# A change to a kernel

A Trainium2 kernel in raw Bass. Each change is traced through the code before it is run; then its result is given, and at the end why.

## The inputs

From the reference program:

~~~python
D_MODEL = 1024
BATCH = 1
SEQ = 512
DEPTH = 1
CHUNK = 64
Q_BLOCK = 128
PLE_DIM = 256
D_MIX = D_MODEL
D_ATTN = D_MIX // 2
D_CONV = D_MIX - D_ATTN
N_HEADS_A = 4
HEAD_DIM_V = D_ATTN // N_HEADS_A
HEAD_DIM_QK = HEAD_DIM_V // 2
CONV_WIDTH = 3
N_IN_PARTS = 8
D_IN = 4 * D_ATTN + 4 * D_CONV
EPS = 1e-6
SUBLN_EPS = 1e-5
DEPTH_2 = 2
N_A_LAYERS = DEPTH_2 // 2
N_B_LAYERS = DEPTH_2 - N_A_LAYERS
CHUNK_2 = 128
A_WIDTH = 2 * D_MODEL
A_GROUPS = 8
A_GROUP_CH = A_WIDTH // A_GROUPS
HEAD_DIM = 64
N_Q_HEADS = D_MODEL // HEAD_DIM
N_KV_HEADS = 4
Q_PER_KV = N_Q_HEADS // N_KV_HEADS
B_WIDTH = N_Q_HEADS * HEAD_DIM
KV_WIDTH = N_KV_HEADS * HEAD_DIM
WINDOW = 128
BLOCK = 128
_drawn_inputs = setup_inputs
def setup_inputs(seed=0):
    out = dict(first_inputs(seed))
    for name, value in second_inputs(seed + 1).items():
        if name != "x":
            out[name + "_2"] = value
    return out
def setup_inputs(seed=0):
    import zlib
    import numpy as np
    out = dict(_drawn_inputs(seed))
    spreads = {}
    factors = {'lambda_k1': 2.773,
     'lambda_q2': 2.922,
     'subln_gain': 13.305,
     'post_norm_gain': 8.912,
     'ple_norm_gain': 17.183,
     'a_ln_g_2': 17.826,
     'a_ln_b_2': 42.163,
     'a_b_s_2': 4.994,
     'a_pre_g_2': 2.682,
     'a_post_g_2': 4.545,
     'kv_norm_g_2': 3.906,
     'b_sinks_2': 30.096,
     'b_pre_g_2': 4.098,
     'b_post_g_2': 17.644}
    for name, (base, spread) in spreads.items():
        noise = np.random.default_rng([zlib.crc32(name.encode()), seed]).standard_normal(out[name].shape)
        drawn = base * np.exp(spread * noise) if base else spread * noise
        out[name] = __import__('jax').numpy.asarray(drawn.astype(out[name].dtype))
    for name, factor in factors.items():
        out[name] = (out[name] * factor).astype(out[name].dtype)
    return out
~~~

## The kernel

This version passes the check below. Parts that the changes do not touch are left out, as marked.

~~~python
import math
from contextlib import ExitStack
from itertools import count
import concourse.bass as bass
from concourse import mybir
P = 128
S = 512
T = S // P
D = 1024
KD = D // P
HALF = 512
NH1, DV1, DQK1 = 4, 128, 64
# ... lines 13 to 23 left out
RAW = UNIT // 2
def weight_units():
# ... lines 26 to 28 left out
    for stage, n in (("q", 0), ("k", 1)):
# ... lines 30 to 32 left out
        for stage, n in (("c", 5), ("u", 6), ("b", 4), ("zc", 7)):
# ... lines 34 to 36 left out
    u += [("gate", 2 * c + kh, "T", "w_ple_gate", 4 * kh, 512 * c) for c in range(2) for kh in range(2)]
    u += [("v4", q, "S", "a_w_in_2", 0, AW + 1024 * (q // 7)) for q in range(14)]
    for half in range(2):
        for j in range(4 * half, 4 * half + 4):
            u += [("z4", j, "F", "a_w_in_2", 0, 2 * AW + 256 * j), ("u4", j, "F", "a_w_in_2", 0, 256 * j)]
        u += [(f"a{half}", 2 * c + kh, "T", "a_w_out_2", 8 * half + 4 * kh, 512 * c)
              for c in range(2) for kh in range(2)]
    u += [("v5", 0, "F", "w_v_2", 0, 0), ("k5", 0, "F", "w_k_2", 0, 0)]
    for stage, j in (("q5", 0), ("q5", 1), ("z5", 0), ("q5", 2), ("z5", 1), ("q5", 3), ("z5", 2), ("z5", 3)):
        u += [(stage, j, "F", "b_w_in_2", 0, 1024 * (stage == "z5") + 256 * j)]
    u += [("f", 2 * c + kh, "T", "b_w_out_2", 4 * kh, 512 * c) for kh in range(2) for c in range(2)]
    return u
UNITS = weight_units()
SLOTTED = [n for n, u in enumerate(UNITS) if u[0] != "v5"]
SLOT = {n: k % 2 for k, n in enumerate(SLOTTED)}
# ... lines 52 to 57 stand in the diff
LOADS7 = (("11", 0), ("21", 1), ("12", 2), ("22", 2), ("12", 0), ("22", 1), ("22", 0), ("21", 0))
ADDED7 = {3: (6, 7), 4: (8, 9), 6: (8, 9), 7: (8, 9)}
OPERAND7 = (0, 1, 4, 3, 6, 5, 7)
def landings():
    seen, at = [0] * 10, {}
    for n, (s, j, kind, *_) in enumerate(UNITS):
        if kind != "S":
            for h in range(2):
                seen[(2 * WHOLE[n] + h) % 4] += 16
                at[n, h] = seen[(2 * WHOLE[n] + h) % 4]
        elif j % 7 == 0:
            for k, (_, r) in enumerate(LOADS7):
                for h in range(2):
                    room = ADDED7.get(k, ROOM[ROOMS[s, j // 7][r]])[h]
                    seen[room] += 16
                    at[s, j // 7, k, h] = seen[room]
    return at
LANDED = landings()
# ... lines 76 to 93 left out
def tensor_order():
# ... lines 95 to 109 left out
    o += [("Th", "wo", 0, 0, t) for t in range(T)] + [("tr", "p", 0, k) for k in range(2)]
# ... lines 111 to 113 left out
    for t in range(T):
        o += [("ple", t, c) for c in range(2)]
        if t:
            o += [("tr", "x1", t - 1, j) for j in range(2)]
    o += [("T", "gate", 0, 0, 0)] + [("tr", "x1", 3, j) for j in range(2)]
    o += [("T", "gate", 0, 0, t) for t in range(1, T)] + [("wt", j) for j in range(2)]
    o += [("T", "gate", 0, 1, t) for t in range(2)] + [("rw", j) for j in range(2)]
# ... lines 121 to 128 stand in the diff
            o += [("F", s, 2 * j + f) for s in ("z4", "u4") for f in range(2)]
            o += [("s4", 2 * j + f) for f in range(2)]
        o += [("T", f"a{half}", c, kh, t) for c in range(2 - half) for kh in range(2) for t in range(T)]
    o += [("T", "a1", 1, 0, t) for t in (0, 1, 2)] + [("T", "a1", 1, 1, t) for t in (0, 1)] + [("T", "a1", 1, 0, 3)]
    o += [("Th", "a1", 1, 1, 2)] + turn("n", 0) + [("T", "a1", 1, 1, 2), ("Th", "a1", 1, 1, 3)]
    o += turn("n", 1) + [("T", "a1", 1, 1, 3)]
    o += [("v5", 0), ("v5", 1), ("Fa", "k5", 0)] + turn("n", 2) + [("Fa", "k5", 1)] + turn("n", 3)
    o += [("v5", 2), ("v5", 3)] + [("F", "k5", f) for f in range(2)] + [("F", "q5", f) for f in range(2)]
# ... lines 137 to 150 left out
BLOCK = {b: n + 1 for n, b in enumerate(ORDER)}
def bank_of(b):
    kind = b[0]
    if kind == "tr":
        name, t, j = b[1:]
        return {"x": (2 * t + j) % 4, "p": 4 + j, "x1": t + 4 * j, "h": (2 * t + j) % 4,
                "n": (2 * t + j) % 4}[name]
    if kind in ("F", "Fa", "Fk"):
        s, f = b[1:]
        if s in ("z4", "u4"):
            return 4 * (f // 2 % 2) + f % 2 + 2 * (s == "u4")
        if s == "k5":
            return 6 + f
        if s in ("q5", "z5"):
            return ([("q5", 0), ("q5", 1)] + JOBS2).index((s, f)) % 3
        return [x[1:] for x in ORDER if x[0] == "F"].index((s, f)) % 4
    if kind in ("T", "Th"):
        s, c, _, t = b[1:]
        if s == "f":
            return BANKS_F[c][t]
        return t + 4 * (1 if s == "v" else c % 2)
    if kind == "S":
        s, q, r = b[1:]
        return r + BANK7[q % 7]
    if kind == "s4":
        return 4 * (b[1] // 2 % 2) + b[1] % 2
    return {"sc": lambda i, m: 4 + m, "tw": lambda i: 6, "pv": lambda i: 7, "ta": lambda h: 4,
            "ple": lambda t, c: t + 4 * c, "wt": lambda j: 4 + j, "rw": lambda j: 6 + j,
            "v5": lambda t: 4 + t % 2, "s5": lambda s, m: 4 + m, "t5": lambda s, kt: 6 + kt,
            "o5": lambda s: 3}[kind](*b[1:])
# ... lines 181 to 192 left out
def previous_in_bank():
    last, before = {}, {}
    for b in ORDER:
        bank = bank_of(b)
# ... lines 197 to 201 left out
def program(nc, x, p, pre_norm_gain, w_in, lambda_q1, lambda_k1, lambda_q2, lambda_k2, subln_gain,
# ... lines 203 to 211 left out
    with ctx:
        sb = lambda name, shape, dt=f32: ctx.enter_context(nc.sbuf_tensor(name, shape, dt))
        sem = lambda name: ctx.enter_context(nc.semaphore(name))
        raw = sb("raw", [P, 4, RAW])
# ... lines 216 to 225 left out
        with nc.sbuf_tensor("parts", [P, 4, AW], f32r) as parts:
# ... lines 227 to 262 left out
        psum = [ctx.enter_context(nc.psum_tensor(f"bank{b}", [P, HALF], f32)) for b in range(8)]
# ... lines 264 to 277 left out
        v5 = lambda t, part: parts[:, t, D + 256 * part:D + 256 * (part + 1)]
        khi = lambda g: parts[:, g, D + 512:D + 1024]
        klo = lambda g: rests[:, g + 2 * (g // 2), :]
        q5 = lambda f, m: parts[:, 2 * (f // 2 % 2) + f % 2, m * HALF:(m + 1) * HALF]
        bias2 = lambda g: (smA if g % 2 == 0 else smB)[:, :].rearrange("p (h k) -> p h k", h=4)
        dist2 = smC[:, 0:256]
# ... lines 284 to 291 stand in the diff
        room7 = lambda s, g, r, h: (lambda n: raw[:, n, :] if n < 4 else gain[:, n - 3, :])(ROOM[ROOMS[s, g][r]][h])
        out_v4 = lambda t, c: big[:, t, c * HALF:(c + 1) * HALF]
        hT = lambda j: big[:, :, D + j * HALF:D + (j + 1) * HALF]
        s7 = lambda act, i: act[:, 2 * i:2 * i + 2, :].rearrange("p a (b c) -> p (a b) c", b=2)
        def quarter7(s, g, nth, h):
            _, _, _, name, _, c0 = UNITS[UNIT_NO[s, 7 * g]]
            quarter, r = LOADS7[nth]
# ... lines 299 to 301 left out
            return room7(s, g, r, h).rearrange("p (k c) -> p k c", k=2), src, raw_in[ADDED7.get(nth, ROOM[ROOMS[s, g][r]])[h]]
        def of_product(s, q, h):
            n = UNIT_NO[s, q]
            w = slice(h * RAW, (h + 1) * RAW)
            return room7(s, q // 7, LOADS7[OPERAND7[q % 7]][1], h), whi[:, SLOT[n], w], wlo[:, SLOT[n], w]
        ACTS = {"x": (actA_hi, actA_lo), "p": (actA_hi, actA_lo), "x1": (actA_hi, actA_lo),
# ... lines 308 to 315 left out
        raw_in = [sem(f"raw_in{n}") for n in range(6)] + [sem(f"{n}_added{h}") for n in ("t3", "t") for h in range(2)]
        small_in, gain_in = sem("small_in"), [sem(f"gain_in{g}") for g in range(3)]
        p_in, ws_in, bs_in, stored = sem("p_in"), sem("ws_in"), sem("bs_in"), sem("stored")
        dve_scaled, w_scaled, w_hi, w_lo = sem("dve_scaled"), sem("w_scaled"), sem("w_hi"), sem("w_lo")
        pe_block = sem("pe_block")
# ... lines 321 to 326 left out
        hi = {n: sem(f"hi_{n}") for n in ("x", "p", "x1", "h", "n", "conv", "attn", "y4", "y5")}
        lo = {n: sem(f"lo_{n}") for n in hi}
# ... lines 329 to 341 left out
                                                      sem("attn_normed"), sem("attn_out"))
        post_scaled, x1_ready, e_copied, e_normed = (sem("post_scaled"), sem("x1_ready"),
                                                     sem("e_copied"), sem("e_normed"))
# ... lines 345 to 351 stand in the diff
        part_copied, part_added, a_gained, h3_ready = (sem("part_copied"), sem("part_added"),
                                                       sem("a_gained"), sem("h3_ready"))
        v5_hi, v5_lo, k5_hi, k5_lo, q5_hi, q5_lo = (sem("v5_hi"), sem("v5_lo"), sem("k5_hi"), sem("k5_lo"), sem("q5_hi"),
# ... lines 355 to 402 left out
        def last_block(n):
            s, j, kind = UNITS[n][:3]
            if kind == "P":
                return BLOCK["ple", T - 1, 1]
            if s == "v5":
                return BLOCK["v5", T - 1]
            if kind == "F":
                return BLOCK["F", s, 2 * j + 1]
            if kind == "S":
                return BLOCK["S", s, j, 1]
            return max(BLOCK["T", s, j // 2, j % 2, t] for t in range(T))
        block = ctx.enter_context(nc.Block())
        @block.sync
        def _(sp):
            def load_half(n):
                s, j, kind, name, k0, c0 = UNITS[n // 2]
                r = 2 * WHOLE[n // 2] + n % 2
                if s == "z4" and j == 0:
# ... lines 421 to 428 stand in the diff
                dst = raw[:, r % 4, :].rearrange("p (k c) -> p k c", k=tiles)
                sp.dma_start(dst, src).then_inc(raw_in[r % 4], 16)
            def load7(s, g, nth, h):
# ... lines 432 to 438 stand in the diff
                sp.wait_ge(x1_ready, T)
                sp.wait_ge(e_normed, T)
                for h in range(2):
                    load7("v4", 0, 2, h)
                for h in range(2):
                    sp.wait_ge(w_lo, before + 1 + h)
                    load7("v4", 0, 1, h)
                for h in range(2):
                    sp.wait_ge(w7_lo, 2 * 1 + h + 1)
                    load7("v4", 0, 5, h)
                for h in range(2):
                    sp.wait_ge(w7_lo, 2 * 3 + h + 1)
                    load7("v4", 1, 0, h)
                for h in range(2):
                    sp.wait_ge(w7_lo, 2 * 5 + h + 1)
                    load7("v4", 1, 1, h)
                for h in range(2):
                    sp.wait_ge(w7_lo, 2 * 6 + h + 1)
                    load7("v4", 1, 2, h)
                for h in range(2):
                    sp.wait_ge(w7_lo, 2 * 8 + h + 1)
                    load7("v4", 1, 5, h)
            spread = lambda row, n: row.to_broadcast([P, n])
            def x_load(t):
                sp.dma_start(resid[:, t], x[0, t * P:(t + 1) * P, :]).then_inc(x_in[t], 16)
            x_load(0)
            sp.dma_start(gain[:, 0], spread(pre_norm_gain[0:1, :], D)).then_inc(gain_in[0], 16)
# ... lines 466 to 472 left out
            for n, v in enumerate((lambda_q1, lambda_k1, lambda_q2, lambda_k2)):
                sp.dma_start(lamv[:, n], spread(v[0:1, :], DQK1)).then_inc(small_in, 16)
            sp.dma_start(sinks[:, :], spread(b_sinks_2[0:1, :], NQ)).then_inc(small_in, 16)
            with nc.allow_non_contiguous_dma(reason="columns of gains, a few KB"):
                sp.dma_start(subg[:, 0:1], subln_gain[0].rearrange("(p a) -> p a", a=1)).then_inc(small_in, 16)
                for j in range(3):
                    sp.dma_start(convc[:, j], conv_w[0, j].rearrange("(f p) -> p f", p=P)).then_inc(small_in, 16)
                for dst, src in ((lng, a_ln_g_2[0]), (lnb, a_ln_b_2[0]), (kvg, kv_norm_g_2), (bg, b_pre_g_2[0])):
                    sp.dma_start(dst[:, :], src.rearrange("(f p) -> p f", p=P)).then_inc(small_in, 16)
            def p_load():
                sp.wait_ge(base_step, 1)
                sp.dma_start(ptok[:, :].rearrange("p (t c) -> p t c", t=T),
                             p[0, 0].rearrange("(t p) c -> p t c", p=P)).then_inc(p_in, 16)
            def gain_loads():
                sp.wait_ge(pe_block, BLOCK["sc", 15, 1])
                sp.dma_start(gain[:, 1], spread(post_norm_gain[0:1, :], D)).then_inc(gain_in[1], 16)
                sp.dma_start(gain[:, 2], spread(ple_norm_gain[0:1, :], D)).then_inc(gain_in[2], 16)
                sp.dma_start(gain[:, 0], spread(a_pre_g_2[0:1, :], D)).then_inc(gain_in[0], 16)
            def ws_load():
                sp.wait_ge(conv_out, 4)
                sp.dma_start(wsr.rearrange("t (g s) -> t g s", g=NG),
                             a_w_s_2[0].rearrange("g t s -> t g s")).then_inc(ws_in, 16)
            def bs_load():
                sp.wait_ge(pe_block, BLOCK["tr", "p", 0, 1])
                sp.dma_start(bsB[:, :], spread(a_b_s_2[0:1].rearrange("a g t -> a (g t)"), NG * P))\
                  .then_inc(bs_in, 16)
            def apost_load():
                sp.wait_ge(w7_lo, 2 * 13 + 2)
                sp.dma_start(gain[:, 2], spread(a_post_g_2[0:1, :], D)).then_inc(gain_in[2], 16)
            def bpost_load():
                sp.wait_ge(w7_lo, 2 * 13 + 1)
                sp.dma_start(gain[:, 1], spread(b_post_g_2[0:1, :], D)).then_inc(gain_in[1], 16)
# ... lines 505 to 512 left out
            for t in range(T):
                for c in range(2):
                    half = slice(c * HALF, (c + 1) * HALF)
                    sp.wait_ge(out_ready, 2 * t + c + 1)
                    sp.dma_start(out[0, t * P:(t + 1) * P, half], resid[:, t, half]).then_inc(stored, 16)
            sp.wait_ge(stored, 2 * 16 * T)
        @block.gpsimd
        def _(pool):
# ... lines 521 to 528 left out
            def root(name, t, width):
                n = NORMS[name]
                nth = next(roots)
# ... lines 532 to 539 left out
                pool.wait_ge(ms_ready, nth)
# ... lines 541 to 549 left out
            def split_half(n):
                u = n // 2
                s, kind = UNITS[u][0], UNITS[u][2]
                nth = 2 * WHOLE[u] + n % 2
                src = raw[:, nth % 4, :]
                pool.wait_ge(raw_in[nth % 4], LANDED[u, n % 2])
                by_dve = 0 <= n - 2 * UNIT_NO["v5", 0] < 8
                if by_dve:
                    pool.wait_ge(dve_scaled, 4 * (n - 2 * UNIT_NO["v5", 0] + 1))
# ... lines 559 to 566 left out
                if u in SLOT_BEFORE:
                    pool.wait_ge(pe_block, last_block(SLOT_BEFORE[u]))
                if s == "v5":
# ... lines 570 to 572 left out
                for i in range(2):
                    H, _ = halves_of(u, 2 * (n % 2) + i)
                    pool.tensor_scalar(H, src[:, i * HALF:(i + 1) * HALF], 1.0, 1.0,
                                       ALU.mult, ALU.mult).then_inc(w_hi, 1)
                for f in after.get(n - 0.5, ()):
# ... lines 578 to 584 stand in the diff
                pool.wait_ge(ws_in, 16)
                w = wsr.rearrange("t (g s) -> t g s", g=NG)
                pool.affine_select(out=w, in_=w, compare_op=ALU.is_ge, fill=0.0, base=0,
                                   pattern=[[0, NG], [-1, P]], channel_multiplier=1).then_inc(ws_masked, 1)
            def make_dist():
                pool.wait_ge(pe_block, BLOCK["v5", T - 1])
# ... lines 591 to 601 left out
            after = {}
            at = lambda s, j, h: 2 * UNIT_NO[s, j] + h
            for h in range(NH1):
                after[2 * (UNIT_NO["za", 0] + 2 * h + 3) + 1] = [lambda h=h: root_attn(h)]
            after[0] = [lambda: root("x", 1, D), lambda: root("x", 2, D)]
            after[1] = [lambda: root("x", 3, D)]
            after[at("ple", 0, 0)] = [lambda: root("m1", 0, D)]
            after[at("ple", 0, 1)] = [lambda t=t: root("m1", t, D) for t in range(1, T)]
            after[at("gate", 1, 0)] = [lambda t=t: root("e", t, D) for t in range(T)]
            after[at("gate", 0, 1)] = [mask_ws]
            def add_load(g, nth):
                q = {4: 0, 6: 2, 7: 4}.get(nth)
                for h in range(2):
                    dst, src, landed = quarter7("v4", g, nth, h)
                    if q is None:
                        pool.wait_ge(quarter7("v4", g, 2, h)[2], LANDED["v4", g, 2, h])
                    else:
                        pool.wait_ge(w7_lo, 14 * g + 2 * q + h + 1)
# ... lines 620 to 626 stand in the diff
            after[at("v5", 0, 1) - 0.5] = [lambda: root("h3", 0, D), lambda: root("a", 1, D)]
            after[at("v5", 0, 1)] = [lambda: root("h3", 1, D)]
# ... lines 629 to 635 stand in the diff
                    f()
            for t in range(T):
                root("f", t, D)
        @block.scalar
        def _(act):
# ... lines 641 to 649 left out
            def turned(name, t, j):
                b = ("tr", name, t, j)
                act.wait_ge(pe_block, BLOCK[b])
                bank = psum[bank_of(b)][:, :]
# ... lines 654 to 661 stand in the diff
                act.wait_ge(x_in[t], 16)
                for c in range(2):
                    square("x", t, c, resid[:, t, c * HALF:(c + 1) * HALF])
# ... lines 665 to 674 left out
            for t in range(T):
                b = ("T", "v", 0, 1, t)
                act.wait_ge(pe_block, BLOCK[b])
                A(tile(vtok, t), psum[bank_of(b)][:, :], ACT.Copy).then_inc(v_copied, 1)
# ... lines 679 to 684 left out
            for f in range(4):
                act.wait_ge(pe_block, BLOCK["F", "k", f])
                for m in range(2):
                    for half in range(2):
                        A(k1(f, m)[half * DQK1:(half + 1) * DQK1, :],
                          psum[bank_of(("F", "k", f))][m * DQK1:(m + 1) * DQK1, :], ACT.Copy).then_inc(k1_hi, 1)
            def job_out(i):
# ... lines 692 to 698 left out
                if s == "c":
# ... lines 700 to 702 left out
                    A(gcv[:, f % 2, 2:2 + S], bank, ACT.Copy).then_inc(c_copied, 1)
# ... lines 704 to 708 left out
            def conv_hi(i):
                s, f = JOBS1[i]
                if s == "zc":
                    act.wait_ge(conv_out, f + 1)
                    A(actB_hi[:, 4 + f, :], acc[:, f % 2, :], ACT.Copy).then_inc(hi["conv"], 1)
            for i in range(SLOTS1 + 2):
# ... lines 715 to 718 left out
                if 1 <= i < 17:
# ... lines 720 to 723 left out
                    A(wgtT1[:, 0:n], psum[bank_of(b)][:, 0:n], ACT.Copy).then_inc(wt_copied, 1)
                if 2 <= i < 18:
# ... lines 726 to 730 left out
                    if qt == 3:
                        A(tile(qT, h), psum[7][:, :], ACT.Copy).then_inc(attn_copied, 1)
# ... lines 733 to 739 left out
                if i >= 7 and i % 4 == 3:
                    h = i // 4 - 1
                    act.wait_ge(attn_out, h + 1)
                    A(actB_hi[:, h, :], tile(kT, h), ACT.Copy).then_inc(hi["attn"], 1)
# ... lines 744 to 751 left out
            def ple_out(t):
                for c in range(2):
                    b = ("ple", t, c)
                    act.wait_ge(pe_block, BLOCK[b])
                    A(e_sb(t)[:, c * HALF:(c + 1) * HALF], psum[bank_of(b)][:, :], ACT.Copy).then_inc(e_copied, 1)
# ... lines 757 to 764 left out
            for j in range(2):
                act.wait_ge(pe_block, BLOCK["wt", j])
                A(wcT[:, j * HALF:(j + 1) * HALF], psum[bank_of(("wt", j))][:, :], ACT.Copy).then_inc(wct_copied, 1)
            for j in range(2):
                act.wait_ge(pe_block, BLOCK["rw", j])
                A(rwB[:, j * HALF:(j + 1) * HALF], psum[bank_of(("rw", j))][:, :], ACT.Copy).then_inc(rw_copied, 1)
            def gate_out(c, t):
                n = 4 * c + t
                act.wait_ge(pe_block, BLOCK["T", "gate", c, 1, t])
# ... lines 774 to 786 left out
            def turned_h(t):
                for j in range(2):
                    turned("h", t, j)
            def hi_v4(q):
                g, m = divmod(q, 7)
                act.wait_ge(pe_block, last_block(SLOT_BEFORE[UNIT_NO["v4", q]]))
                for h in range(2):
                    src, H, _ = of_product("v4", q, h)
                    act.wait_ge(quarter7("v4", g, OPERAND7[m], h)[2], LANDED["v4", g, OPERAND7[m], h])
                    A(H, src, ACT.Copy).then_inc(w7_hi, 1)
            def sum_hi(i):
                act.wait_ge(s7_made, i + 1)
                A(s7(actA_hi, i), hT(1 - (i == 1))[:, :, S // 2:S], ACT.Copy).then_inc(s7_hi, 1)
            def keep_v4(q, r):
                act.wait_ge(pe_block, BLOCK["S", "v4", q, r])
                A(out_v4(2 + r, 2 * (q // 7)), psum[bank_of(("S", "v4", q, r))][:, :], ACT.Copy).then_inc(x7_kept, 1)
            def gelu_v4(g, t, c, nth):
# ... lines 804 to 809 stand in the diff
            square_x2(0)
            gate_out(1, 2)
            square_x2(1)
            turned_h(0)
# ... lines 814 to 831 stand in the diff
                    for r in range(2):
                        gelu_v4(0, 2 + r, 1, 9 + r)
                if q == 8:
                    for r in range(2):
                        gelu_v4(0, r, 1, 11 + r)
                    for r in range(2):
                        gelu_v4(0, 2 + r, 0, 13 + r)
# ... lines 839 to 844 stand in the diff
                gelu_v4(1, r, 1, 11 + r)
            for r in range(2):
                gelu_v4(1, 2 + r, 0, 13 + r)
# ... lines 848 to 855 left out
            def z4_out(f):
                act.wait_ge(pe_block, BLOCK["F", "z4", f])
                act.wait_ge(z4_gated, f) if f else act.wait_ge(gate_mult, 8)
                A(th[:, :], psum[bank_of(("F", "z4", f))][:, :], ACT.Tanh, scale=0.5).then_inc(z4_tanh, 1)
# ... lines 860 to 872 left out
            for half in range(2):
                for j in range(4 * half, 4 * half + 4):
# ... lines 875 to 878 left out
                    for f in (2 * j, 2 * j + 1):
                        act.wait_ge(y4_made, f + 1)
                        A(actA_hi[:, f % KD, :], acc[:, f % 2, :], ACT.Copy).then_inc(hi["y4"], 1)
                if half == 0:
                    for c in range(2):
                        for t in range(T):
                            act.wait_ge(pe_block, BLOCK["T", "a0", c, 1, t])
                            A(part_(t, c), psum[t + 4 * c][:, :], ACT.Copy).then_inc(part_copied, 1)
            def k5_out(j):
                act.wait_ge(pe_block, BLOCK["F", "k5", j])
                bank = psum[bank_of(("F", "k5", j))]
                for g in range(2):
                    for half in range(2):
                        A(khi(2 * j + g)[half * DH:(half + 1) * DH, :], bank[g * DH:(g + 1) * DH, :],
                          ACT.Copy).then_inc(k5_hi, 1)
# ... lines 894 to 904 left out
            def v5_out(t):
                act.wait_ge(pe_block, BLOCK["v5", t])
                A(v5(t, 0), psum[bank_of(("v5", t))][:, 0:256], ACT.Copy).then_inc(v5_hi, 1)
# ... lines 908 to 930 left out
            for i in range(SLOTS2 + 1):
                if 1 <= i < 17:
                    k0 = 0 if STEPS2[i - 1][1] else P
                    act.wait_ge(rec5, i)
                    for h in (2, 3):
                        pr = prob2(i - 1)[:, h, k0:256]
                        A(pr, pr, ACT.Copy, scale=rr[:, h:h + 1]).then_inc(prob5_act, 1)
# ... lines 938 to 944 left out
                for kt in ((0, 1) if STEPS2[i - 2][1] else (1,)) if 2 <= i < 18 else ():
                    b = ("t5", i - 2, kt)
                    act.wait_ge(pe_block, BLOCK[b])
                    A(pThi(kt), psum[bank_of(b)][:, :], ACT.Copy).then_inc(pt_hi[kt], 1)
# ... lines 949 to 965 left out
                for f in (f for f in MEET2 if MEET2[f] == i):
                    act.wait_ge(y5_made, f + 1)
                    A(actA_hi[:, f, :], acc[:, f % 2, :], ACT.Copy).then_inc(hi["y5"], 1)
# ... lines 969 to 974 left out
        def _(dve):
            V = nc.vector
            def rest(name, t, j):
                b = ("tr", name, t, j)
                n = 2 * t + j if name != "p" else j
                dve.wait_ge(hi[name], n + 1)
                bank = psum[bank_of(b)][:, :]
                H, L = ACTS[name]
                if name == "p":
                    V.tensor_tensor(L[:, j, :], bank, H[:, j, :].bitcast(f32), ALU.subtract).then_inc(lo[name], 1)
                else:
                    at = (slice(None), slice(4 * j, 4 * j + 4), slice(t * P, (t + 1) * P))
                    V.tensor_tensor(L[at], bank.rearrange("p (k c) -> p k c", k=4), H[at].bitcast(f32),
                                    ALU.subtract).then_inc(lo[name], 1)
            def normed(name, norm, t, g, turn):
                dve.wait_ge(rstd_ready[norm], t + 1)
                if t >= 2:
                    dve.wait_ge(pe_block, BLOCK["tr", turn, t - 2, 1])
                r = rstd[:, NORMS[norm], t:t + 1]
                if g is None:
                    ins = V.tensor_scalar(tok[:, t % 2], resid[:, t], r, None, ALU.mult)
                else:
                    ins = V.scalar_tensor_tensor(tok[:, t % 2], resid[:, t], r, gain[:, g], ALU.mult, ALU.mult)
                ins.then_inc(tok_ready[turn], 1)
# ... lines 999 to 1020 left out
            V.tensor_tensor(lams[:, 4:5], lams[:, 3:4], lams[:, 2:3], ALU.subtract).then_inc(lam_step, 1)
# ... lines 1022 to 1030 left out
            for f in range(NH1):
                for m in range(2):
# ... lines 1033 to 1035 left out
                    V.scalar_tensor_tensor(q1(f, m)[other, :], psum[bank_of(("F", "q", f))][own, :], DQK1 ** -0.5,
                                           q1(f, m)[own, :].bitcast(f32), ALU.mult, ALU.subtract).then_inc(q1_lo, 1)
            for f in range(NH1):
                for m in range(2):
                    own = slice(m * DQK1, (m + 1) * DQK1)
                    dve.wait_ge(k1_hi, 4 * f + 2 * m + 2)
                    for half in range(2):
                        V.tensor_tensor(k1_rest(f, m)[half * DQK1:(half + 1) * DQK1, :],
                                        psum[bank_of(("F", "k", f))][own, :], k1(f, m)[own, :].bitcast(f32),
                                        ALU.subtract).then_inc(k1_lo, 1)
            def job_in(i):
# ... lines 1047 to 1053 left out
                if s == "u":
                    dve.wait_ge(c_copied, f + 1)
                    dve.wait_ge(pe_block, BLOCK["F", s, f])
                    V.tensor_tensor(g0[:, 2:2 + S], bank, g0[:, 2:2 + S], ALU.mult).then_inc(g_made, 1)
                if s == "b":
# ... lines 1059 to 1061 left out
                    if f >= 2:
                        dve.wait_ge(lo["conv"], f - 1)
                    V.tensor_scalar(a, g0[:, 0:S], convc[:, 0, f:f + 1], None, ALU.mult).then_inc(taps, 1)
# ... lines 1065 to 1079 left out
            def conv_lo(i):
                s, f = JOBS1[i]
                if s == "zc":
                    dve.wait_ge(hi["conv"], f + 1)
                    V.tensor_tensor(actB_lo[:, 4 + f, :], acc[:, f % 2, :], actB_hi[:, 4 + f, :].bitcast(f32),
                                    ALU.subtract).then_inc(lo["conv"], 1)
# ... lines 1086 to 1112 left out
            for i in range(SLOTS1 + 2):
# ... lines 1114 to 1134 left out
                if i >= 7 and i % 4 == 3:
                    h = i // 4 - 1
                    dve.wait_ge(hi["attn"], h + 1)
                    V.tensor_tensor(actB_lo[:, h, :], tile(kT, h), actB_hi[:, h, :].bitcast(f32),
                                    ALU.subtract).then_inc(lo["attn"], 1)
# ... lines 1140 to 1180 left out
            def rest_h(t):
                for j in range(2):
                    rest("h", t, j)
            def lo_v4(q):
                for h in range(2):
                    src, H, L = of_product("v4", q, h)
                    dve.wait_ge(w7_hi, 2 * q + h + 1)
                    V.tensor_tensor(L, src, H.bitcast(f32), ALU.subtract).then_inc(w7_lo, 1)
            def act_sum(i):
# ... lines 1190 to 1196 stand in the diff
                                            (a22, a22, a11, ALU.subtract), (a22, a12, a22, ALU.add))[i]
                V.tensor_tensor(place, first, second, op).then_inc(s7_made, 1)
            def act_sum_lo(i):
                dve.wait_ge(s7_hi, i + 1)
                V.tensor_tensor(s7(actA_lo, i), hT(1 - (i == 1))[:, :, S // 2:S], s7(actA_hi, i).bitcast(f32),
                                ALU.subtract).then_inc(s7_lo, 1)
            def combine(g, m, place, other, op, waits):
                for r in range(2):
                    t, c = place
                    u, d = other
                    dve.wait_ge(pe_block, BLOCK["S", "v4", 7 * g + m, r])
# ... lines 1208 to 1211 left out
                    V.tensor_tensor(out_v4(t + r, 2 * g + c), psum[bank_of(("S", "v4", 7 * g + m, r))][:, :],
# ... lines 1213 to 1217 left out
            normed("h", "x2", 0, 0, "h")
            gate_in(1, 2)
            normed("h", "x2", 1, 0, "h")
            rest_h(0)
# ... lines 1222 to 1231 stand in the diff
                    combine(g, 4, (2, 0), (2, 0), ALU.add, 0)
                    combine(g, 2, (0, 1), (2, 0), ALU.subtract, 3)
                    combine(g, 3, (2, 0), (2, 0), ALU.add, 3)
                if 1 <= q <= 4:
                    act_sum(q - 1)
                if q < 13:
# ... lines 1238 to 1243 stand in the diff
                    combine(g, 1, (0, 0), (2, 0), ALU.add, 0)
# ... lines 1245 to 1250 stand in the diff
            for t in range(T):
                dve.wait_ge(v_gelu, 14 if t < 2 else 16)
                V.tensor_reduce(nmu[:, 0, t:t + 1], vsum[:, t, :], AX.X, ALU.add).then_inc(mu_step, 1)
                dve.wait_ge(mu_step, 2 * t + 1)
                V.tensor_scalar(nmu[:, 1, t:t + 1], nmu[:, 0, t:t + 1], -1.0 / AW, None, ALU.mult).then_inc(mu_step, 1)
            def z4_in(f):
                dve.wait_ge(z4_tanh, f + 1)
                if f >= 2:
                    dve.wait_ge(lo["y4"], f - 1)
                V.scalar_tensor_tensor(acc[:, f % 2, :], th[:, :], 1.0, psum[bank_of(("F", "z4", f))][:, :],
                                       ALU.add, ALU.mult).then_inc(z4_gated, 1)
            def u4_in(f):
                dve.wait_ge(u4_gelu, f + 1)
                dve.wait_ge(z4_gated, f + 1)
                V.tensor_tensor(acc[:, f % 2, :], acc[:, f % 2, :], gcv[:, f % 2, 0:S], ALU.mult).then_inc(zu_made, 1)
# ... lines 1266 to 1287 left out
            for half in range(2):
                for j in range(4 * half, 4 * half + 4):
# ... lines 1290 to 1301 left out
                    for f in (2 * j, 2 * j + 1):
                        dve.wait_ge(hi["y4"], f + 1)
                        V.tensor_tensor(actA_lo[:, f % KD, :], acc[:, f % 2, :], actA_hi[:, f % KD, :].bitcast(f32),
                                        ALU.subtract).then_inc(lo["y4"], 1)
# ... lines 1306 to 1329 left out
                V.tensor_tensor(v5(t, 1), psum[bank_of(("v5", t))][:, 0:256], v5(t, 0).bitcast(f32), ALU.subtract)\
                    .then_inc(v5_lo, 1)
            def scale_rows(j):
                n = 2 * UNIT_NO["v5", 0] + j
                g = kvg if j < 4 else bg
                nth = 2 * WHOLE[n // 2] + n % 2
                dve.wait_ge(raw_in[nth % 4], LANDED[n // 2, n % 2])
# ... lines 1337 to 1378 left out
            def scores2(i):
                g, b = STEPS2[i]
                k0 = 0 if b else P
                if b == 0:
                    dve.wait_ge(pe_block, BLOCK["v5", T - 1])
# ... lines 1384 to 1397 left out
                V.tensor_tensor(den[:, :], nmx[:, :], sinks[:, 4 * g:4 * g + 4], ALU.subtract).then_inc(sink5, 1)
# ... lines 1399 to 1411 left out
            for j in range(2):
                bank = psum[bank_of(("F", "k5", j))]
                for g in range(2):
                    dve.wait_ge(k5_hi, 4 * j + 2 * g + 2)
                    own = slice(g * DH, (g + 1) * DH)
                    for half in range(2):
                        V.tensor_tensor(klo(2 * j + g)[half * DH:(half + 1) * DH, :], bank[own, :],
                                        khi(2 * j + g)[own, :].bitcast(f32), ALU.subtract).then_inc(k5_lo, 1)
            def q5_rest(f):
                for m in range(2):
                    own, other = slice(m * DH, (m + 1) * DH), slice((1 - m) * DH, (2 - m) * DH)
                    dve.wait_ge(q5_hi, 2 * f + m + 1)
                    V.scalar_tensor_tensor(q5(f, m)[other, :], psum[bank_of(("F", "q5", f))][own, :], DH ** -0.5,
                                           q5(f, m)[own, :].bitcast(f32), ALU.mult, ALU.subtract).then_inc(q5_lo, 1)
# ... lines 1426 to 1428 left out
            for i in range(SLOTS2 + 1):
                if 1 <= i < 17:
                    probs2(i - 1)
                for kt in ((0, 1) if STEPS2[i - 2][1] else (1,)) if 2 <= i < 18 else ():
                    dve.wait_ge(pt_hi[kt], i - 1 if kt else kt0_steps(i - 2))
                    V.tensor_tensor(pTlo(kt), psum[bank_of(("t5", i - 2, kt))][:, :], pThi(kt).bitcast(f32),
                                    ALU.subtract).then_inc(pt_lo[kt], 1)
# ... lines 1436 to 1443 left out
                for f in (f for f in MEET2 if MEET2[f] == i - 1):
                    dve.wait_ge(hi["y5"], f + 1)
                    V.tensor_tensor(actA_lo[:, f, :], acc[:, f % 2, :], actA_hi[:, f, :].bitcast(f32),
                                    ALU.subtract).then_inc(lo["y5"], 1)
                for f in (f for f in MEET2 if MEET2[f] == i):
                    if f >= 2:
                        dve.wait_ge(lo["y5"], f - 1)
# ... lines 1451 to 1457 left out
                V.tensor_tensor(part_(t, c), psum[bank_of(("T", "f", c, 1, t))][:, :],
                                gain[:, 1, c * HALF:(c + 1) * HALF], ALU.mult)\
# ... lines 1460 to 1462 left out
            for t in range(T):
# ... lines 1464 to 1466 left out
                for c in range(2):
                    half = slice(c * HALF, (c + 1) * HALF)
# ... lines 1469 to 1471 left out
        def _(pe):
            M = nc.tensor.matmul
            def exact(out_, whi_, wlo_, xhi_, xlo_, start, stop):
                M(out_, whi_, xhi_, start=start, stop=False)
                M(out_, whi_, xlo_, start=False, stop=False)
# ... lines 1477 to 1483 stand in the diff
                aH, aL = READS[stage]
                tokens = slice(0, S)
                if stage == "k5":
                    tokens = slice(0, S // 2) if kind == "Fa" else slice(S // 2, S)
                aH, aL = aH[:, :, tokens], aL[:, :, tokens]
                out_ = psum[bank_of(("F", stage, f))][:, tokens]
                first, last = (0, KD // 2) if kind == "Fk" else (KD // 2 * ((stage, f) in JOBS2), KD)
                for k in range(first, last):
                    c = slice(k * 256 + (f % 2) * P, k * 256 + (f % 2) * P + P)
                    ins = exact(out_, H[:, c], L[:, c], aH[:, k, :], aL[:, k, :], k == 0, k == KD - 1)
                return ins
            def token_major(stage, c, kh, t, head=False):
                first = HEADS.get((stage, c, kh, t), 0)
                H, L = weights_of(stage, 2 * c + kh, head and first <= 2)
                aH, aL = READS[stage]
                bank = bank_of(("T", stage, c, kh, t))
                rows = slice(t * P, (t + 1) * P)
# ... lines 1501 to 1506 left out
            def seven(s, q, r):
                m, n = q % 7, UNIT_NO[s, q]
                bank = psum[bank_of(("S", s, q, r))][:, :]
                for k in range(4):
# ... lines 1511 to 1516 left out
                    pe.wait_ge(w7_lo, 2 * q + k // 2 + 1)
                    ins = exact(bank, aH, aL, whi[:, SLOT[n], w], wlo[:, SLOT[n], w], k == 0, k == 3)
                return ins
            def turn(name, t, j):
                bank = psum[bank_of(("tr", name, t, j))]
                for k in range(4):
                    if name == "p":
                        src = ptok[:, k * PLE + j * P:k * PLE + (j + 1) * P]
                    elif name == "x1":
                        src = resid[:, t, (4 * j + k) * P:(4 * j + k + 1) * P]
                    else:
                        src = tok[:, t % 2, (4 * j + k) * P:(4 * j + k + 1) * P]
                    ins = nc.tensor.transpose(bank[:, k * P:(k + 1) * P], src, ident[:, :])
                return ins
            def ready(b):
                kind = b[0]
                if kind == "tr":
                    name, t, j = b[1:]
                    if name == "p":
                        pe.wait_ge(p_in, 16)
                    elif name == "x1":
# ... lines 1538 to 1543 stand in the diff
                    if s == "q":
                        pe.wait_ge(lo["x"], 2 * T)
                    if s == "k5":
                        pe.wait_ge(lo["n"], T if kind == "Fa" else 2 * T)
                if kind in ("T", "Th"):
                    c, kh, t = b[2:]
                    if s == "v":
                        pe.wait_ge(lo["x"], 2 * t + 1 + kh)
                    if s == "wo":
                        pe.wait_ge(*((lo["attn"], NH1 - (kind == "Th")) if kh == 0 else (lo["conv"], 4)))
                    if s == "gate":
                        pe.wait_ge(lo["x1"], 2 * t + 1 + kh)
                    if s in ("a0", "a1"):
                        pe.wait_ge(lo["y4"], KD * int(s[1]) + 4 * (kh + 1))
                    if s == "f":
                        pe.wait_ge(lo["y5"], 4 * (kh + 1))
                if kind == "S":
                    q, r = b[2:]
# ... lines 1562 to 1567 stand in the diff
                    pe.wait_ge(lo["p"], 2)
                if kind == "v5":
                    pe.wait_ge(lo["n"], 2 * (s + 1))
# ... lines 1571 to 1599 left out
            def work(b):
# ... lines 1601 to 1633 left out
                if kind == "ple":
                    t, c = b[1:]
                    H, L = weights_of("ple", 0)
                    rows = slice(t * P, (t + 1) * P)
                    for k in range(2):
                        w = slice(k * D + c * HALF, k * D + (c + 1) * HALF)
                        ins = exact(bank[:, :], actA_hi[:, k, rows], actA_lo[:, k, rows], H[:, w], L[:, w],
# ... lines 1641 to 1652 left out
                        ins = M(bank[:, n * P:(n + 1) * P], big[:, n, f * P:(f + 1) * P],
                                wcT[:, (f // 2) * P:(f // 2 + 1) * P], start=True, stop=True)
                    return ins
# ... lines 1656 to 1662 stand in the diff
                        w = slice((k % 2) * 256, (k % 2 + 1) * 256)
                        ins = exact(bank[:, 0:256], actB_hi[:, k, rows], actB_lo[:, k, rows], H[:, w], L[:, w],
                                    k == 0, k == KD - 1)
                    return ins
                if kind == "s5":
# ... lines 1668 to 1670 left out
                    keys = slice((blk - 1) * P + k0, (blk + 1) * P)
# ... lines 1672 to 1715 left out
~~~

## The check

Each version is built for the chip and then run in the instruction-level simulator with its race detector on. The run must end, and the outputs must be finite and agree with the reference within bounds. A version can fail by a data race, a semaphore race, a deadlock, NaN or inf, wrong values, a read of memory that it has not written, or a refusal by the build. The simulator fills memory that was never written with NaN and refuses most reads of bytes that still belong to an earlier tile. The race detector takes semaphore waits and drains, with what follows from them, as order. Queue order serves between TensorE's matmuls and transposes, except in the row-tile case below; on another engine it does not order a compute instruction's write after an earlier compute instruction's read, whatever the distance. It also counts as data races, when nothing orders them, two engines on one PSUM bank and 32-partition quadrant, reads included; two matmuls from different row tiles of one tiling mode into one bank and quadrant; and two Pool instructions in which different Q7 cores both read or both write the same 16 partitions, the cores being counted from each operand's start partition. A wait on an engine's compute instruction covers its earlier compute instructions. Most reads of SBUF or PSUM bytes last written under another tensor's name are refused, padding included.

## Change 1, to the kernel above

~~~diff
--- before.py
+++ after.py
@@ -52,6 +52,7 @@
 SLOT_BEFORE = {n: SLOTTED[k - 2] for k, n in enumerate(SLOTTED) if k >= 2}
 UNIT_NO = {(s, j): n for n, (s, j, *_) in enumerate(UNITS)}
 WHOLE = {n: k for k, n in enumerate(n for n, u in enumerate(UNITS) if u[2] != "S")}
+SPLIT = {n: k for k, n in enumerate(n for n, u in enumerate(UNITS) if u[2] != "S" and u[:2] != ("z4", 0))}
 BANK7 = (4, 6, 0, 2, 4, 6, 2)
 ROOMS = {("v4", 0): "BAG", ("v4", 1): "GAB"}
 ROOM = {"A": (0, 1), "B": (2, 3), "G": (4, 5)}
@@ -121,8 +122,8 @@
     o += [("T", "gate", 0, 1, t) for t in range(2, T)]
     turn = lambda name, t: [("tr", name, t, j) for j in range(2)]
     o += [("T", "gate", 1, 0, t) for t in range(T)] + [("T", "gate", 1, 1, t) for t in range(3)]
-    o += [("Th", "gate", 1, 1, 3)] + turn("h", 0) + [("T", "gate", 1, 1, 3), ("S", "v4", 0, 0)] + turn("h", 1)
-    o += [("S", "v4", 0, 1)] + turn("h", 2) + [("S", "v4", 1, 0)] + turn("h", 3) + [("S", "v4", 1, 1)]
+    o += [("Th", "gate", 1, 1, 3)] + turn("h", 0) + [("T", "gate", 1, 1, 3)] + turn("h", 1)
+    o += [("S", "v4", 0, 0)] + turn("h", 2) + [("S", "v4", 0, 1)] + turn("h", 3) + [("S", "v4", 1, r) for r in range(2)]
     o += [("S", "v4", q, r) for q in range(2, 14) for r in range(2)]
     for half in range(2):
         for j in range(4 * half, 4 * half + 4):
@@ -284,8 +285,8 @@
         prob2 = lambda s: (tok[:, 0, :], tok[:, 1, :], prob3[:, :])[s % 3].rearrange("p (h k) -> p h k", h=4)
         pThi = lambda kt: pT3[:, kt, :]
         pTlo = lambda kt: pT1[:, :] if kt else pT3[:, 2, :]
-        def halves_of(n, c):
-            w = slice(c * HALF, (c + 1) * HALF)
+        def halves_of(n, c, count=1):
+            w = slice(c * HALF, (c + count) * HALF)
             if UNITS[n][0] == "v5":
                 return v5hi[:, w], v5lo[:, w]
             return whi[:, SLOT[n], w], wlo[:, SLOT[n], w]
@@ -345,7 +346,7 @@
         wct_copied, rw_copied = sem("wct_copied"), sem("rw_copied")
         gate_tanh, gate_mult, x2_ready = sem("gate_tanh"), sem("gate_mult"), sem("x2_ready")
         w7_hi, w7_lo, x7_kept, c7_made = sem("w7_hi"), sem("w7_lo"), sem("x7_kept"), sem("c7_made")
-        s7_made, s7_hi, s7_lo = sem("s7_made"), sem("s7_hi"), sem("s7_lo")
+        s7_made, s7_hi, s7_lo, h_copied = sem("s7_made"), sem("s7_hi"), sem("s7_lo"), sem("h_copied")
         v_gelu, mu_step, v_normed = sem("v_gelu"), sem("mu_step"), sem("v_normed")
         z4_tanh, z4_gated, u4_gelu, zu_made = sem("z4_tanh"), sem("z4_gated"), sem("u4_gelu"), sem("zu_made")
         s4_bias, s4_scaled, y4_made = sem("s4_bias"), sem("s4_scaled"), sem("y4_made")
@@ -421,8 +422,10 @@
                     sp.wait_ge(w7_lo, 2 * 10 + n % 2 + 1)
                 elif s == "u4" and j == 0:
                     sp.wait_ge(w7_lo, 2 * 12 + n % 2 + 1)
+                elif (s, j) == ("z4", 1):
+                    sp.wait_ge(w7_lo, 28 + n % 2 + 1)
                 elif r >= 4:
-                    sp.wait_ge(w_lo, r - 3)
+                    sp.wait_ge(w_lo, 2 * SPLIT[n // 2 - 2 if s != "v5" else n // 2 - 2] + n % 2 + 1)
                 tiles, cols = {"F": (4, 256), "T": (2, 512), "P": (1, 1024)}[kind]
                 k = k0 + tiles * (n % 2)
                 src = MATRICES[name][k * P:(k + tiles) * P, c0:c0 + cols].rearrange("(k p) c -> p k c", p=P)
@@ -432,7 +435,7 @@
                 dst, src, landed = quarter7(s, g, nth, h)
                 sp.dma_start(dst, src).then_inc(landed, 16)
             def loads_v4():
-                before = 2 * WHOLE[UNIT_NO["gate", 3]]
+                before = 2 * SPLIT[UNIT_NO["gate", 3]]
                 for h in range(2):
                     sp.wait_ge(w_lo, before - 1 + h)
                     load7("v4", 0, 0, h)
@@ -578,7 +581,7 @@
                     f()
                 for i in range(2):
                     H, L = halves_of(u, 2 * (n % 2) + i)
-                    pool.wait_ge(w_hi, 2 * nth + i + 1)
+                    pool.wait_ge(w_hi, 4 * SPLIT[u] + 2 * (n % 2) + i + 1)
                     ins = pool.tensor_tensor(L, src[:, i * HALF:(i + 1) * HALF], H.bitcast(f32), ALU.subtract)
                 ins.then_inc(w_lo, 1)
             def mask_ws():
@@ -620,7 +623,7 @@
                     pool.dma_start(dst, src, accum_op=ALU.add).then_inc(landed, 16)
             after[at("gate", 3, 1)] = [lambda: add_load(0, 3), lambda: add_load(0, 4)]
             after[at("gate", 3, 1)] += [lambda t=t: root("x2", t, D) for t in range(T)]
-            after[at("gate", 3, 1)] += [lambda g=g, n=n: add_load(g, n) for g in range(2) for n in (3, 4, 6, 7)[2 - 2 * g:]]
+            after[at("gate", 3, 1)] += [lambda g=g, n=n: add_load(g, n) for g in range(2) for n in ((6, 7), (4, 3, 6, 7))[g]]
             after[at("u4", 0, 1)] = [lambda t=t: root("ln", t, AW) for t in range(T)]
             after[at("q5", 1, 0)] = [make_dist]
             after[at("v5", 0, 0)] = [lambda: root("a", 0, D)]
@@ -629,7 +632,7 @@
             after[at("k5", 0, 0)] = [lambda: root("a", 2, D)]
             after[at("k5", 0, 1)] = [lambda: root("h3", 2, D), lambda: root("a", 3, D), lambda: root("h3", 3, D)]
             for n in range(2 * len(UNITS)):
-                if n // 2 not in WHOLE:
+                if n // 2 not in SPLIT:
                     continue
                 split_half(n)
                 for f in after.get(n, ()):
@@ -654,8 +657,6 @@
                 if name == "p":
                     A(actA_hi[:, j, :], bank, ACT.Copy).then_inc(hi[name], 1)
                 else:
-                    if name == "h":
-                        A(hT(j)[:, :, t * P:(t + 1) * P], bank.rearrange("p (k c) -> p k c", k=4), ACT.Copy)
                     A(ACTS[name][0][:, 4 * j:4 * j + 4, t * P:(t + 1) * P],
                       bank.rearrange("p (k c) -> p k c", k=4), ACT.Copy).then_inc(hi[name], 1)
             def square_x(t):
@@ -804,6 +805,18 @@
                 act.wait_ge(c7_made, 14 * g + nth)
                 A(out_v4(t, 2 * g + c), out_v4(t, 2 * g + c), ACT.Gelu_apprx_tanh,
                   accum_out=vsum[:, t, 2 * g + c:2 * g + c + 1]).then_inc(v_gelu, 1)
+            def copied_h(t):
+                for j in range(2):
+                    b = ("tr", "h", t, j)
+                    act.wait_ge(pe_block, BLOCK[b])
+                    A(hT(j)[:, :, t * P:(t + 1) * P], psum[bank_of(b)][:, :].rearrange("p (k c) -> p k c", k=4),
+                      ACT.Copy).then_inc(h_copied, 1)
+            def hi_z4():
+                n = UNIT_NO["z4", 0]
+                act.wait_ge(pe_block, last_block(SLOT_BEFORE[n]))
+                for h in range(2):
+                    act.wait_ge(raw_in[2 + h], LANDED[n, h])
+                    A(halves_of(n, 2 * h, 2)[0], raw[:, 2 + h, :], ACT.Copy).then_inc(w7_hi, 1)
             hi_v4(0)
             gate_out(1, 0)
             gate_out(1, 1)
@@ -814,18 +827,23 @@
             gate_out(1, 3)
             square_x2(2)
             turned_h(1)
+            copied_h(0)
             square_x2(3)
             hi_v4(1)
             turned_h(2)
-            keep_v4(0, 0)
-            keep_v4(0, 1)
-            turned_h(3)
+            copied_h(1)
+            copied_h(2)
+            copied_h(3)
+            for r in range(2):
+                keep_v4(0, r)
             for q in range(1, 14):
                 g, m = divmod(q, 7)
                 if q < 13:
                     hi_v4(q + 1)
                 if 1 <= q <= 4:
                     sum_hi(q - 1)
+                if q == 1:
+                    turned_h(3)
                 if m == 0:
                     for r in range(2):
                         keep_v4(q, r)
@@ -839,6 +857,7 @@
                 if m == 3:
                     for r in range(2):
                         gelu_v4(g, r, 0, 1 + r)
+            hi_z4()
             for r in range(2):
                 gelu_v4(1, 2 + r, 1, 9 + r)
             for r in range(2):
@@ -1190,7 +1209,7 @@
                 upper, lower = slice(0, S // 2), slice(S // 2, S)
                 a11, a12, a21, a22 = hT(0)[:, :, upper], hT(1)[:, :, upper], hT(0)[:, :, lower], hT(1)[:, :, lower]
                 if i == 0:
-                    dve.wait_ge(hi["h"], 2 * T)
+                    dve.wait_ge(h_copied, 2 * T)
                 else:
                     dve.wait_ge(s7_lo, i)
                 place, first, second, op = ((a22, a21, a22, ALU.subtract), (a21, a11, a21, ALU.subtract),
@@ -1222,10 +1241,9 @@
             gate_in(1, 3)
             rest_h(1)
             normed("h", "x2", 2, 0, "h")
+            normed("h", "x2", 3, 0, "h")
             lo_v4(1)
             rest_h(2)
-            normed("h", "x2", 3, 0, "h")
-            rest_h(3)
             for q in range(1, 14):
                 g, m = divmod(q, 7)
                 if m == 5:
@@ -1238,6 +1256,8 @@
                     lo_v4(q + 1)
                 if 1 <= q <= 4:
                     act_sum_lo(q - 1)
+                if q == 1:
+                    rest_h(3)
                 if m == 0:
                     combine(0, 6, (2, 0), (2, 0), ALU.add, 7)
                 if m == 2:
@@ -1245,6 +1265,11 @@
                 if m == 6:
                     combine(g, 2, (2, 1), (2, 0), ALU.subtract, 7)
                     combine(g, 5, (0, 1), (0, 1), ALU.add, 5)
+            n = UNIT_NO["z4", 0]
+            for h in range(2):
+                H, L = halves_of(n, 2 * h, 2)
+                dve.wait_ge(w7_hi, 28 + h + 1)
+                V.tensor_tensor(L, raw[:, 2 + h, :], H.bitcast(f32), ALU.subtract).then_inc(w7_lo, 1)
             combine(1, 6, (2, 0), (2, 0), ALU.add, 7)
             dve.wait_ge(bs_in, 16)
             V.tensor_scalar(bsB[:, :], bsB[:, :], 0.5, None, ALU.mult).then_inc(cols_scaled, 1)
@@ -1477,7 +1502,10 @@
                 return M(out_, wlo_, xhi_, start=False, stop=stop)
             def weights_of(stage, j, first_half=False):
                 n = UNIT_NO[stage, j]
-                pe.wait_ge(w_lo, 2 * WHOLE[n] + (1 if first_half else 2))
+                if (stage, j) == ("z4", 0):
+                    pe.wait_ge(w7_lo, 30)
+                else:
+                    pe.wait_ge(w_lo, 2 * SPLIT[n] + (1 if first_half else 2))
                 return whi[:, SLOT[n], :], wlo[:, SLOT[n], :]
             def feature_major(kind, stage, f):
                 H, L = weights_of(stage, f // 2)
@@ -1538,6 +1566,8 @@
                         pe.wait_ge(x1_ready, t + 1)
                     else:
                         pe.wait_ge(tok_ready[name], t + 1)
+                        if name == "h" and t >= 2:
+                            pe.wait_ge(h_copied, 2 * t - 2)
                     return
                 s = b[1]
                 if kind in ("F", "Fa"):
@@ -1562,6 +1592,7 @@
                     g, m = divmod(q, 7)
                     if m in (2, 3, 4, 5):
                         pe.wait_ge(s7_lo, m - 1)
+                        pe.wait_ge(h_copied, 2 * T)
                     else:
                         pe.wait_ge(lo["h"], {0: 2 * r + 1, 1: 2 * r + 2, 6: 2 * (2 + r) + 2}[m])
                 if kind == "ple":
@@ -1656,7 +1687,7 @@
                 if kind == "v5":
                     t = b[1]
                     n = UNIT_NO["v5", 0]
-                    pe.wait_ge(w_lo, 2 * WHOLE[n] + 2)
+                    pe.wait_ge(w_lo, 2 * SPLIT[n] + 2)
                     rows = slice(t * P, (t + 1) * P)
                     for k in range(KD):
                         H, L = halves_of(n, k // 2)
~~~

### Trace

1. Hunks in order.
- `SPLIT`: numbers the non-S units without ("z4",0).
- `ORDER`: now tr h0, T gate(1,1,3), tr h1, S(0,0), tr h2, S(0,1), tr h3, S(1,0), S(1,1).
- `halves_of` gains `count`.
- New semaphore `h_copied`.
- `load_half`: ("z4",1) waits on `w7_lo` 29, 30; the `r >= 4` branch on `w_lo` through `SPLIT`.
- `loads_v4`: `before` through `SPLIT`.
- `split_half`: `w_hi` count through `SPLIT`.
- Pool `add_load` order for g=1 becomes 4, 3, 6, 7.
- Pool loop skips ("z4",0).
- `turned`: the copy of the bank into `hT(j)` is removed.
- New ACT `copied_h` (banks 0 to 3 into `hT`) and `hi_z4` (`raw[:,2+h]` into `whi`).
- ACT order: `copied_h` placed, `turned_h(3)` moved into q == 1.
- `hi_z4()` after the loop.
- `act_sum(0)` waits `h_copied >= 8`.
- DVE: `normed("h",..,3)` earlier, `rest_h(3)` moved into q == 1.
- DVE: low half of ("z4",0), `w7_lo` 29, 30.
- PE: `weights_of`, `ready` for tr h and S, and v5 use `SPLIT`, `w7_lo`, `h_copied`.

2. Banks. tr h uses `(2 * t + j) % 4`: t=0 banks 0,1; t=1 banks 2,3; t=2 banks 0,1; t=3 banks 2,3. S uses `r + BANK7[q % 7]`: q=0 banks 4,5; q=1 banks 6,7; q=2 banks 0,1; q=3 banks 2,3. `h_copied` rises by 2 per t and ends at 8.

3. Is a bank overwritten before `copied_h` reads it? tr h2 waits `h_copied >= 2`, which is `copied_h(0)` done; tr h3 waits for 4, which is `copied_h(1)` done. S(2) and S(3) have m in (2,3,4,5) and wait for 8. The write-after-read on all four banks is closed by these PE waits. The waits built from `previous_in_bank` are left out.

4. Does `copied_h(0)` read banks 0,1 while DVE reads them? Each bank now has three readers:
- ACT `turned`, which increments `hi["h"]`;
- DVE `rest`, which waits `hi[name] >= n + 1`, reads `bank` and increments `lo["h"]`;
- ACT `copied_h`, whose only wait is `act.wait_ge(pe_block, BLOCK[b])` for its own tr block.

Before the change the `hT` copy stood in front of the instruction that increments `hi`, so the DVE wait covered it. Now it follows. The Trainium skill, "PSUM — Partial Sum Buffer", states that a ScalarE read and a VectorE read of one bank and quadrant at once collide, and both here span 128 partitions. An order must come from a wait that ACT has made earlier.

5. Waits on ACT before `copied_h(0)`. The ACT sequence is `turned_h(0)`, `gate_out(1,3)`, `square_x2(2)`, `turned_h(1)`, `copied_h(0)`. The DVE sequence is `normed(0)`, `gate_in(1,2)`, `normed(1)`, `rest_h(0)`, `gate_in(1,3)`, `rest_h(1)`, `normed(2)`, `normed(3)`, `lo_v4(1)`, `rest_h(2)`.
- `turned_h(1)` waits on tr h1, which waits `tok_ready >= 2` from `normed(1)`; that stands before `rest_h(0)` and does not cover it.
- `gate_out(1,3)` waits on T gate(1,1,3), which needs `lo["x1"]`, also earlier.
- `square_x2(2)` and the rest of `gate_out` are left out, as is `gate_in`. By position `square_x2(2)` needs at most the product of `gate_in(1,2)`, which precedes `rest_h(0)`. `gate_in(1,3)` is the first DVE work after `rest_h(0)`, and the squaring that matches it, `square_x2(3)`, stands after `copied_h(0)`.

No printed line puts `rest_h(0)` before `copied_h(0)`. In the other direction `rest_h(0)` waits only `hi["h"] >= 1, 2`, which come from `turned_h(0)`. The pair is unordered on banks 0 and 1 in the printed code.

6. `copied_h(1)`, banks 2,3. It follows `turned_h(2)`, which waits on tr h2. That block waits `tok_ready >= 3` from `normed(2)`, and `normed(2)` stands after `rest_h(1)` on DVE. A wait on an engine's compute instruction covers its earlier compute instructions, so `rest_h(1)` has finished and this trip is ordered.

7. `copied_h(2)`, banks 0,1, against `rest_h(2)`. ACT runs `turned_h(2)`, `copied_h(1)`, `copied_h(2)` with only `pe_block` waits for tr h2, tr h1, tr h2. DVE runs `rest_h(2)` once `hi["h"]` reaches 5 and 6, the increments of `turned_h(2)`. Could tr h2 depend on `rest_h(2)`? It cannot, because `rest_h(2)` reads what tr h2 writes. Could `rest_h(2)` depend on `copied_h(2)`? The DVE waits before it are `w7_hi >= 3, 4` in `lo_v4(1)` from `hi_v4(1)`, the waits in `normed(3)` on `rstd_ready` and tr h1, and `hi["h"]`. On ACT all of these lead back to instructions issued before `copied_h(2)`: `square_x2(3)`, `hi_v4(1)`, `turned_h(2)`. `rest`, `normed`, `lo_v4` and `copied_h` are printed whole, and the first wait on `h_copied` by DVE comes later, in `act_sum(0)`. The ACT read of `psum[0]` in `copied_h(2)` and the DVE read of `psum[0]` in `rest("h",2,0)` have no order on any schedule: a PSUM bank conflict.

8. `copied_h(3)`, banks 2,3. `rest_h(3)` now waits `hi["h"] >= 7, 8` from `turned_h(3)`, which ACT issues after `copied_h(3)`; that wait covers the copy.

9. Can the run stop before step 7 is reached? tr h2 needs `copied_h(0)` and `normed(2)`, whose root needs `square_x2(2)`; both precede `turned_h(2)`. `hi_v4(1)` waits for `last_block(SLOT_BEFORE[...])`, unit gate 3, done before tr h1. S(0,0) needs `lo["h"] >= 1`. tr h3 needs `copied_h(1)` and `normed(3)`, and `normed(3)` waits on tr h1 for `tok[:,1]`. No cycle forms. Later, at q=1, `hi_v4(2)` waits S(0,1); `act_sum(0)` gets `h_copied = 8`; `sum_hi(0)`, `turned_h(3)`, `act_sum_lo(0)`, `rest_h(3)` follow in a chain, and of `lo["h"]` S(1,r) needs only 2, 4.

10. The z4 split. With `WHOLE` unchanged, the rooms of ("z4",0) are `(2*WHOLE+h) % 4`; the new code fixes them at 2+h. ("z4",1) lies two units later and so takes the same rooms, and it waits `w7_lo >= 29, 30`, the new DVE increments after 28 from `lo_v4(0..13)`. The parity of `WHOLE` depends on unit lines that are left out. Slot reuse: `hi_z4` waits the last block of v4 q=12, and `u4` 0 on Pool waits that of q=13. PE waits `w7_lo >= 30`. Widths agree: two halves are 1024 columns, as `split_half` takes from one room.

11. `w_lo` counts. For a unit before z4, `2*SPLIT[u-2] + h + 1 = r - 3`, as before. For ("u4",1), unit u−2 is ("u4",0), which is in `SPLIT`; ("z4",0), ("u4",0) and ("z4",1) take earlier branches, so no missing key is looked up. `4*SPLIT[u] + 2*(n%2) + i + 1` counts two `w_hi` increments per half that Pool still splits.

12. Pool order 4, 3 for g=1. Both add into semaphores (8,9) and (6,7) respectively, so `LANDED` is unchanged: 4, 6, 7 keep their order on (8,9). Load 4 waits `w7_lo >= 15, 16`; load 3 is first needed at q=10, later than that, which leaves no cycle.

13. Weighing. Steps 3, 6 and 8 to 12 close. Step 5 shows a probable conflict of `copied_h(0)` with `rest_h(0)`, resting partly on omitted lines. Step 7 shows a conflict of `copied_h(2)` with `rest_h(2)` on banks 0,1 from printed lines alone, and step 9 shows that it is reached. The forecast is a data race between ScalarE and VectorE reads of one PSUM bank.

Verdict before the run: it fails with a data race (chance of passing: 4 in 100).

### Result

The version failed with a data race.

~~~text
PsumBankConflict: PSUM bank conflict (core 0): Activation READ(bank0) and the earlier DVE READ(bank0) both use PSUM bank 0, partitions 0-31, and nothing orders them: the earlier instruction is DVE instruction #276 and engine Activation is only synchronized with DVE instructions through #275.
Prior Instruction I-3354 : DVE TensorTensor wait:S[hi_h]>=1 out=[dt.float32r@actB_lo_set:[[4096, 128], [512, 4], [1, 128]]] in=[dt.float32@bank0_set:[[512, 128], [1, 512]], dt.float32@actB_hi_set:[[4096, 128], [512, 4], [1, 128]]] op=AluOpType.subtract  update:S[lo_h]++1
Current Instruction I-2071 : ACT Activation wait:S[pe_block]>=175 out=[dt.float32@big_set+1024:[[8192, 128], [2048, 4], [1, 128]]] in=[dt.float32@bank0_set:[[512, 128], [1, 512]], 0, 1, 0] func=ActivationFunctionType.Copy  update:S[h_copied]++1
~~~

## Trying a fix

Step 5 found this: DVE #276, waiting `hi_h` >= 1, is `rest("h", 0, 0)`; the ACT read at `pe_block` >= 175 is `copied_h(0)`, bank 0. `copied_h` must wait on `lo["h"]` for trips 0 to 2; at trip 3, before `turned_h(3)`, that would deadlock.

~~~diff
--- before.py
+++ after.py
@@ -809,4 +809,6 @@
                 for j in range(2):
                     b = ("tr", "h", t, j)
+                    if t < 3:
+                        act.wait_ge(lo["h"], 2 * t + j + 1)
                     act.wait_ge(pe_block, BLOCK[b])
                     A(hT(j)[:, :, t * P:(t + 1) * P], psum[bank_of(b)][:, :].rearrange("p (k c) -> p k c", k=4),
~~~

Counts 1 to 6 of `lo["h"]` put each `rest` read before the copy of its bank; trip 3 stays ordered by `hi["h"]` 7 and 8. The new waits add no cycle: `rest_h(2)` needs only `hi_v4(1)`, `square_x2(3)` and `turned_h(2)`, all earlier on ACT. A fault in the z4 split or the reordered adds could have been hidden, but the printed counts agree, so a pass is likely. Chance of passing: 85 in 100.

The patched version passed the check.

The pass confirms order on all four trips in the simulator; the patched version was not run on a chip. The patch cures the fault. Its waits at t=1 repeat the order of step 6, so "must wait" is too strict for that trip. By step 7 the pair at t=2 needs an order too, but no run tested those waits alone. "needs only" is too narrow: `normed(3)`, ahead of `rest_h(2)`, also waits on tr h1.

## Why change 1 failed

The rule: accesses of two engines to one bank and quadrant need an order from semaphore waits or drains, reads included. The check states it, and the Trainium skill, "PSUM — Partial Sum Buffer", agrees. Before the change the `hT` copy stood inside `turned`, ahead of the copy that increments `hi[name]`, so `dve.wait_ge(hi[name], n + 1)` covered it. After the change `copied_h(0)` comes later on ACT than the increments that `rest_h(0)` waits for, and its own wait on `pe_block` does not cover `rest_h(0)`.

By the same page, reads that overlap on a chip raise `PSUM_COLLISION` and mostly return wrong data; whether these overlap there is not run.

The trace in hindsight. Step 4's last sentence is too strict: a wait on DVE can order the pair as well, as in step 8. Step 5 rested on the left-out `square_x2`, `gate_out` and `gate_in`, judged "by position"; the message settles it, since ACT's order with DVE stops one instruction short of the subtract. Step 13 rested the forecast on step 7, calling step 5 only "probable", yet step 5's pair comes first in ACT's order. Step 7's fault holds in the printed code but was not the one reported; in the patched version the `lo["h"]` waits for 5 and 6 order that pair. Step 10's room parity rested on left-out lines; the patched version's pass settles it for the simulator.

To carry over. When a PSUM read is moved out from before the instruction whose semaphore another engine waits on, list every reader of that bank and quadrant and find an order by waits, direct or through other engines, between each pair on different engines. A wait on the TensorE writer alone does not order two readers.
